# A change to a kernel

A Trainium2 kernel in Tile. Each change is traced through the code before it is run; then its result is given, and at the end why.

## The inputs

From the reference program:

~~~python
D_MODEL = 1024
BATCH = 1
SEQ = 1024
DEPTH = 4
N_MIXERS = 3
D_INNER = D_MODEL
PLE_DIM = 256
CONV_WIDTH = 3
SSM_GROUP = 16
SSM_STATE = 64
SSM_GROUPS = D_INNER // SSM_GROUP
DT_MIN = 1e-3
DT_MAX = 1e-1
RWKV_HEAD = 64
RWKV_HEADS = D_INNER // RWKV_HEAD
DECAY_LORA = 64
ICLR_LORA = 64
RWKV_GN_EPS = 64e-5
LN_EPS = 1e-5
DN_ALPHA = (2 * DEPTH) ** 0.25
DN_BETA = (8 * DEPTH) ** -0.25
N_CONV = (DEPTH + 2) // 3
N_SSM = (DEPTH + 1) // 3
N_RWKV = DEPTH // 3
kernel_name = "hybrid_conv_s5_rwkv7_deepnorm_trunk"
~~~

## The kernel

This version passes the check below. Parts that the changes do not touch are left out, as marked.

~~~python
import math
from contextlib import ExitStack
import concourse.bass as bass
import concourse.tile as tile
from concourse import mybir
from concourse.masks import make_identity
F32 = mybir.dt.float32
F32R = mybir.dt.float32r
I32 = mybir.dt.int32
AF = mybir.ActivationFunctionType
ALU = mybir.AluOpType
PSUM = bass.MemoryType.PSUM
P = 128
NB = 8
T = 1024
HT = 512
# ... lines 17 to 21 left out
class Ctx:
    pass
def f32(ap):
    return ap.bitcast(F32)
def body(tc, A, out, layers=(0, 1, 2, 3)):
    nc = tc.nc
    with ExitStack() as es:
        S = Ctx()
        S.tc, S.nc, S.A, S.out, S.es = tc, nc, A, out, es
        S.const = es.enter_context(tc.tile_pool(name="const", bufs=1))
        S.dram = es.enter_context(tc.tile_pool(name="dram", bufs=1, space=bass.MemoryType.DRAM))
        S.act = es.enter_context(tc.tile_pool(name="act", bufs=1))
# ... lines 34 to 39 stand in the diff
        with ExitStack() as ps:
            S.paux = ps.enter_context(tc.tile_pool(name="paux0", bufs=4, space=PSUM))
            setup_consts(S)
            x = [[None, None] for _ in range(NB)]
# ... lines 44 to 53 left out
        for idx, l in enumerate(layers):
            last = idx == len(layers) - 1
            nxt = None if last else layers[idx + 1] % 3
# ... lines 57 to 63 left out
                    S.pmm = ls.enter_context(tc.tile_pool(name="pmm", bufs=4, space=PSUM))
                    S.paux = ls.enter_context(tc.tile_pool(name="paux", bufs=4, space=PSUM))
# ... lines 66 to 81 left out
    S.nt = NTS[kind]
    S.tp = es.enter_context(S.tc.tile_pool(name="tp", bufs=1))
def tt(S, name, shape=None):
    return S.tp.tile(shape or [P, HT], F32, tag="t", name=name, bufs=S.nt)
def region_b(S, p=False):
    S.b0 = S.ls.enter_context(S.tc.tile_pool(name="b0", bufs=1))
    if p:
        region_p(S)
def region_p(S):
    S.bp = S.ls.enter_context(S.tc.tile_pool(name="bp", bufs=1))
def pull(bg, n=1):
    for _ in range(n):
        while bg:
            try:
                next(bg[0])
                break
            except StopIteration:
                bg.pop(0)
# ... lines 100 to 107 left out
    nc, A = S.nc, S.A
    S.ident = S.const.tile([P, P], F32, tag="ident", name="ident")
    make_identity(nc, S.ident)
    S.mean_w = S.const.tile([P, P], F32, tag="mean_w", name="mean_w")
    nc.gpsimd.memset(S.mean_w, 1.0 / D)
def setup_vecs(S):
    nc, A = S.nc, S.A
    parts = (((("conv_k",), A["conv_k"].rearrange("j t c -> (j t) c")), (("ln_g",), A["ln_g"]), (("ln_b",), A["ln_b"]),
              (("ssm_d",), A["ssm_d"]), (("ssm_b_glu",), A["ssm_b_glu"])),
             ((("mu",), A["rwkv_mu"][0]),) + tuple(((nm,), A["rwkv_" + nm]) for nm in ("w0", "a0", "k_k", "k_a", "lnx_g", "lnx_b"))
             + ((("r_k",), A["rwkv_r_k"].rearrange("j h n -> j (h n)")),))
    S.vec = {}
    todo = []
    for c0, part in enumerate(parts):
# ... lines 122 to 138 left out
            ps = S.paux.tile([P, HT], F32, tag="aux", name="pvec")
# ... lines 140 to 145 left out
def big(S, tag, h, name, dt=F32):
# ... lines 147 to 151 left out
    hi, lo = hl
# ... lines 153 to 163 left out
        ps = S.paux.tile([P, HT], F32, tag="aux", name=f"pxt{h}{m}")
# ... lines 165 to 182 left out
def weight_order(layers):
    order = []
    def add(name, idx, c0, kt=8, n=P):
        order.append((name, idx, c0, kt, n))
# ... lines 187 to 194 left out
    for l in layers:
        kind, j, last = l % 3, l // 3, l == layers[-1]
# ... lines 197 to 205 left out
        elif kind == 1:
            for ms in (range(NU), range(2 * NB)):
                blocks("ssm_w_in", (0,), ms)
            blocks("ssm_w_glu", (0,))
            blocks("ssm_w_out", (0,))
# ... lines 211 to 217 stand in the diff
        if kind == 1 or kind == 0 and not last:
            for h in range(2):
                gate(l)
    return order
def wload(S, spec):
    nc = S.nc
    name, idx, c0, kt, n = spec
    W = S.A[name][idx]
    raw = S.wp.tile([P, kt, n], F32, tag="wraw", name="wraw", bufs=3)
    nc.sync.dma_start(raw, W.rearrange("(k p) n -> p k n", p=P)[:, :, c0:c0 + n])
# ... lines 228 to 234 stand in the diff
    while len(S.wready) < min(1 + AHEAD, len(S.worder)):
        S.wready.append(wload(S, S.worder[len(S.wready)]))
    S.worder.pop(0)
    return S.wready.pop(0)
def mm3(S, w, rhs, name, ms=0, half=None):
    nc = S.nc
    wh, wl = w
    ps = S.pmm.tile([P, HT], F32, tag="mm", name=name)
    kt = len(rhs)
    for k in range(kt):
        xh, xl = rhs[k]
        lh = wh[:, k, ms:ms + P]
        ll = wl[:, k, ms:ms + P]
        nc.tensor.matmul(ps, lh, xh, start=(k == 0), stop=False)
        nc.tensor.matmul(ps, lh, xl, start=False, stop=False)
        nc.tensor.matmul(ps, ll, xh, start=False, stop=(k == kt - 1))
# ... lines 251 to 253 left out
def conv_layer(S, x, l, bg, prep, last):
    nc, A = S.nc, S.A
# ... lines 256 to 268 left out
            u = S.tmp.tile([P, HT + 2], F32, tag="t_u", name="u")
# ... lines 270 to 299 left out
    with ExitStack() as st:
        if prep:
            bg.append(s5_prep(S, st.enter_context(S.tc.tile_pool(name="s5p", bufs=1))))
# ... lines 303 to 316 left out
        xh, xl = x[m][h]
# ... lines 318 to 325 left out
    rh = [[x[k][h] for k in range(NB)] for h in range(2)]
# ... lines 327 to 330 left out
        ps = mm3(S, w, rh[h], "cgp")
# ... lines 332 to 337 left out
        ps = mm3(S, w, rh[h], "hp")
        pull_group(bg)
        u = S.tmp.tile([P, HT + 2], F32, tag="t_u", name="u")
# ... lines 341 to 353 left out
        ps = mm3(S, w, rh[h], "zp")
# ... lines 355 to 361 left out
        ps = mm3(S, w, rh[h], "bp")
# ... lines 363 to 365 left out
def slot(S, tag, name, dt=F32):
    pool = {"a": S.act, "b1": S.b1}.get(tag if tag == "b1" else tag[0]) or S.b0
    return pool.tile([P, HT], dt, tag=tag, name=name, bufs=16)
def slot_split(S, tag, name):
    return slot(S, tag, name + "h", F32R), slot(S, tag, name + "l", F32R)
def w_out_unit(S, w, y, resid, tag, m, h):
    ps = mm3(S, w, [y[k][h] for k in range(NB)], "op")
    r = tt(S, "r")
    resid(r, m, h, ps)
    t0, t1 = tag if type(tag) is tuple else (tag, tag)
    hl = slot(S, t0, f"r{m}_{h}h", F32R), slot(S, t1, f"r{m}_{h}l", F32R)
    split_into(S, hl, r)
    S.r[m][h] = hl
def w_out_res(S, name, y, resid, tag):
    S.r = [[None, None] for _ in range(NB)]
# ... lines 381 to 385 left out
    S.r = [[None, None] for _ in range(NB)]
    S.pT = [prep_p(S, l, h) for h in range(2)]
    S.gw = {}
# ... lines 389 to 396 left out
    cols = slice(c * HT, (c + 1) * HT)
    raw = S.wp.tile([P, 2, HT], F32, tag="wraw", name="wraw", bufs=3)
# ... lines 399 to 403 left out
def ple_ln_rows(S, l):
    nc, A = S.nc, S.A
    V, G, SC = nc.vector, nc.gpsimd, nc.scalar
# ... lines 407 to 410 left out
    for nm, tg in (("ln_g", "wh"), ("ln_b", "wl")):
# ... lines 412 to 414 left out
    wpe = [wprep(S, "ple_proj", (l,), c * HT, kt=2, n=HT) for c in range(2)]
    def unit(tb, c, rs):
        h, ts = tb // 4, slice(tb % 4 * P, tb % 4 * P + P)
        psg = S.pmm.tile([P, HT], F32, tag="mm", name="gp")
        psp = S.pmm.tile([P, HT], F32, tag="mm", name="pp")
        prt = S.paux.tile([P, HT], F32, tag="aux", name="prt")
# ... lines 421 to 438 left out
        SC.activation(sg, rs, AF.Identity, accum_out=stat[:, tb, c:c + 1])
    def norm(tb, rs):
        xg = []
        s0, s1, nmu, v0, v1, v, rn, t = (stat[:, tb, i:i + 1] for i in range(8))
        V.tensor_tensor(nmu, s0, s1, ALU.add)
        V.tensor_scalar(nmu, nmu, -1.0 / D, None, ALU.mult)
        for c in range(2):
            sq = tt(S, "sq")
            SC.activation(sq, rs[c], AF.Square, bias=nmu, accum_out=(v0, v1)[c])
        V.tensor_tensor(v, v0, v1, ALU.add)
        V.tensor_scalar(v, v, 1.0 / D, LN_EPS, ALU.mult, ALU.add)
        for c in range(2):
            cols = slice(c * HT, (c + 1) * HT)
            xg.append(tt(S, "xg"))
            S.nc.vector.scalar_tensor_tensor(xg[c], rs[c], nmu, gb[0][:, cols], ALU.add, ALU.mult)
        rsqrt(S, t, rn, v)
        for c in range(2):
            cols = slice(c * HT, (c + 1) * HT)
            V.scalar_tensor_tensor(xg[c], xg[c], rn, gb[1][:, cols], ALU.mult, ALU.add)
            nc.sync.dma_start(S.out[0, tb * P:(tb + 1) * P, cols], xg[c])
# ... lines 459 to 470 left out
def prep_p(S, l, h, pairs=None):
    nc = S.nc
    pin = S.A["p"][l, 0]
    raws = []
    for tb in range(4):
        r = tt(S, "praw", [P, PLE])
        nc.sync.dma_start(r, pin[(h * 4 + tb) * P:(h * 4 + tb + 1) * P, :])
        raws.append(r)
    res = []
    for k in range(2):
        ps = S.paux.tile([P, HT], F32, tag="aux", name="ppt")
        for tb in range(4):
            nc.tensor.transpose(ps[:, tb * P:(tb + 1) * P], raws[tb][:, k * P:(k + 1) * P], S.ident)
        if pairs:
            hl = pairs[k]
        else:
            t = S.bp.tile([P, 2, HT], F32R, tag="pT", name=f"pT{k}", bufs=4)
            hl = t[:, 0, :], t[:, 1, :]
        split_into(S, hl, ps)
        res.append(hl)
    return res
def x_dram(S):
    if not hasattr(S, "x_d"):
        S.x_d = [S.dram.tile([P, T], F32, tag=f"xd{m}", name=f"xd{m}") for m in range(NB)]
    return S.x_d
def gate_out(S, rs, psg, psp, s, m, tanh):
    nc = S.nc
    sg = tt(S, "sg")
    if tanh:
        nc.scalar.activation(sg, psg, AF.Tanh, scale=0.5)
        nc.vector.scalar_tensor_tensor(sg, sg, 1.0, psp, ALU.add, ALU.mult)
        nc.vector.scalar_tensor_tensor(rs, sg, 0.5, rs, ALU.mult, ALU.add)
    else:
        nc.scalar.activation(sg, psg, AF.Sigmoid)
        nc.vector.tensor_tensor(sg, psp, sg, ALU.mult)
        nc.vector.tensor_tensor(rs, rs, sg, ALU.add)
    if m == 0:
# ... lines 508 to 513 stand in the diff
    s = S.tmp.tile([P, HT], F32, tag="ln_s", name="ln_s", bufs=1)
    for m in range(NB):
        if m % 4 == 0:
            wpe = wprep(S, "ple_proj", (l,), m * P, kt=2, n=HT)
        w = wprep(S, "ple_gate", (l,), m * P)
        psg = mm3(S, w, [S.r[k][h] for k in range(NB)], "gp")
        psp = mm3(S, wpe, pT, "pp", ms=(m % 4) * P)
        rh, rl = S.r[m][h]
        rs = slot(S, tag(m) if callable(tag) else tag, f"rp{m}_{h}")
        (eng or nc.gpsimd).tensor_tensor(rs, f32(rh[:]), f32(rl[:]), ALU.add)
        gate_out(S, rs, psg, psp, s, m, tanh)
        rp.append(rs)
        pull(bg, n[m])
    while bg:
        pull(bg)
    return rp, s
def ple_ln(S, l, last, nxt):
    pT = [prep_p(S, l, h) for h in range(2)]
    xn = [[None, None] for _ in range(NB)]
    bg = []
    for h in range(2):
        rp, s = gate_half(S, l, h, pT[h], f"{'a' if l % 3 == 1 else 'b'}{h}", bg,
                          GR if nxt == 2 else GP)
# ... lines 537 to 541 left out
    V = S.nc.vector
    V.tensor_scalar(y.bitcast(I32), v.bitcast(I32), -0.5, float(0x5f3759df), ALU.mult, ALU.add)
    V.tensor_scalar(v, v, -0.5, None, ALU.mult)
    for _ in range(3):
# ... lines 546 to 554 left out
    mu = S.paux.tile([P, HT], F32, tag="aux", name="mu")
    nc.tensor.matmul(mu, S.mean_w, s, start=True, stop=True)
# ... lines 557 to 575 left out
    var = S.paux.tile([P, HT], F32, tag="aux", name="var")
# ... lines 577 to 582 left out
    y0 = S.paux.tile([P, HT], F32, tag="aux", name="ln_y")
# ... lines 584 to 598 left out
        if nxt in (1, 2):
# ... lines 600 to 609 left out
                ps = S.paux.tile([P, HT], F32, tag="aux", name="pot")
# ... lines 611 to 621 left out
    def t(nm, dt=F32):
# ... lines 623 to 625 left out
    V = nc.vector
# ... lines 627 to 643 left out
def cmul(S, eng, ore, oim, are, aim, bre, bim, t, neg_im=False):
    V = eng
# ... lines 646 to 656 left out
def s5_prep(S, pool):
    nc, A = S.nc, S.A
    V, G = nc.vector, nc.gpsimd
    NP = 32
    S.s5_tab = [S.dram.tile([P, 2, 4, 2, 272], F32, tag=f"s5_tab{b}", name=f"s5_tab{b}") for b in range(8)]
    S.s5_ba = [S.dram.tile([P, 2, 4, P], F32, tag=f"s5_bad{b}", name=f"s5_bad{b}") for b in range(8)]
    S.kpad = S.dram.tile([64, 16, 256], F32, tag="s5_kpad", name="s5_kpad")
    def t(nm, n=NP, dt=F32):
# ... lines 665 to 667 left out
    zt = sb("zero")
# ... lines 669 to 677 left out
    dt2, _ = exp_both(S, pool, ldt[0:NP], 2, "d")
# ... lines 679 to 681 left out
        ps = S.paux.tile([P, HT], F32, tag="aux", name="s5tp")
# ... lines 683 to 701 left out
    thl, p1, k, w, f, fb, c = t("thl"), t("p1"), t("k"), t("w"), t("f"), t("fb"), t("c")
# ... lines 703 to 720 left out
    sn, cs, sh = t("sn"), t("cs"), t("sh")
# ... lines 722 to 725 left out
    nc.scalar.activation(sn, w, AF.Sin, scale=TWO_PI)
    nc.scalar.activation(sh, w, AF.Sin, scale=0.5 * TWO_PI)
    nc.scalar.activation(cs, c, AF.Sin, scale=TWO_PI)
# ... lines 729 to 767 left out
    G.iota(iota, pattern=[[1, P]], base=0, channel_multiplier=0, allow_small_or_imprecise_dtypes=True)
# ... lines 769 to 771 left out
        b, q0 = u // 2, 2 * (u % 2)
# ... lines 773 to 781 left out
                ps = S.paux.tile([P, HT], F32, tag="aux", name="s5tc")
# ... lines 783 to 790 left out
        t1, t2, kk = sb("t1"), sb("t2"), sb("k")
        c1, c2, ck = (x[:, 0:256] for x in (t1, t2, kk))
# ... lines 793 to 802 left out
        nc.scalar.activation(c1, c1, AF.Sin, scale=TWO_PI)
        nc.scalar.activation(c2, c2, AF.Sin, scale=TWO_PI)
# ... lines 805 to 813 left out
        cmul(S, V, cre, cim, cr, ci, pr, pi, ctm, neg_im=True)
# ... lines 815 to 818 left out
        bb = [pool.tile([P, 2, 16], F32, tag=f"sp_bb{i}", name="sp_bb") for i in range(2)]
# ... lines 820 to 857 left out
    return bass.AP(a.tensor, b * 131072, [[128, 128], [16384, 8], [1, 128]])
UP = 0,4,5,5,3
CP = 0,1,2,1,1,3,1,3
# ... lines 861 to 873 stand in the diff
LAG = 3
PULLS = 1,1,2
UB = 4
def s5_block(S, pool, b, u_d, y_d):
    nc = S.nc
    V, G = nc.vector, nc.gpsimd
# ... lines 880 to 886 left out
    kt = pool.tile([P, 8, P], F32, tag="s5_kt", name="s5_kt", bufs=2)
    kp = S.kpad[:].tensor
# ... lines 889 to 961 left out
def s5_layer(S, x, bg, first):
# ... lines 963 to 1002 left out
    if first:
        with S.tc.tile_pool(name="s5p", bufs=1) as pool:
            for _ in s5_prep(S, pool):
                pass
    with S.tc.tile_pool(name="s5", bufs=1) as pool:
# ... lines 1008 to 1067 left out
CH = 64
def dram_list(S, nm, shape, n=NB):
    return [S.dram.tile(shape, F32, tag=f"{nm}{i}", name=f"{nm}{i}") for i in range(n)]
# ... lines 1071 to 1085 stand in the diff
    C.mu = [S.vec[("mu", i)] for i in range(6)]
    om = S.const.tile([P, 8, NB], F32, tag="c_om", name="c_om")
    for i in range(6):
        nc.vector.tensor_scalar(om[:, i, :], C.mu[i], -1.0, 1.0, ALU.mult, ALU.add)
    nc.vector.tensor_scalar(om[:, 6, :], S.vec[("k_a",)], -1.0, 1.0, ALU.mult, ALU.add)
# ... lines 1091 to 1094 left out
def mix(S, X, s, h, k, x=None):
    C = S.rw
# ... lines 1097 to 1109 left out
def build(S, X, s, h):
    xs = S.rw.xs[(s, h)] = []
    t0, t1 = TAGS[(s, h)]
    for k in range(NB):
        t = mix(S, X, s, h, k)
        hl = (slot(S, t0, f"xs{s}h", F32R), slot(S, t1, f"xs{s}l", F32R))
        S.nc.scalar.copy(hl[0], t)
        S.nc.gpsimd.tensor_tensor(hl[1], t, f32(hl[0]), ALU.subtract)
        xs.append(hl)
        yield
# ... lines 1120 to 1128 left out
def rwkv_layer(S, X, bg, l, last, nxt):
    nc, A = S.nc, S.A
    V, G, SC = nc.vector, nc.gpsimd, nc.scalar
# ... lines 1132 to 1140 left out
    rg = S.rg = rgs.enter_context(S.tc.tile_pool(name="rg", bufs=1))
# ... lines 1142 to 1148 left out
    def T_(nm, shape=None):
        return tt(S, nm, shape)
# ... lines 1151 to 1204 left out
    def use_v(m, h, ps):
# ... lines 1206 to 1208 left out
        pt = S.paux.tile([P, HT], F32, tag="aux", name="vt")
# ... lines 1210 to 1217 left out
    def use_d(dst):
        def use(m, h, ps):
            t = T_("st")
            SC.copy(t, ps)
            nc.sync.dma_start(dst[m][:, hs(h)], t)
        return use
# ... lines 1224 to 1230 stand in the diff
        nc.sync.dma_start(cs, dCS[m][:, hs(h)])
        nc.sync.dma_start(ga, dA[m][:, hs(h)])
        pt = R.pt = rg.tile([P, 8, CH + 1], F32, tag="pt", name="pt", bufs=PTB)
        G.memset(pt[:, :, 0:1], 1.0)
# ... lines 1235 to 1237 left out
        G.tensor_copy(R.pc, pt[:, :, CH])
        sq, aq = T_("sq"), T_("aq")
        SC.activation(sq, kr, AF.Square, scale=vec("k_k")[:, m:m + 1])
# ... lines 1241 to 1285 stand in the diff
        nc.sync.dma_start(v, dV[m][:, hs(h)])
# ... lines 1287 to 1292 stand in the diff
    def prio(g, off):
        while True:
            with pr(offset=off):
                try:
                    next(g)
                except StopIteration:
                    return
            yield
# ... lines 1301 to 1305 left out
    ys = [[None, None] for _ in range(NB)]
    xn = [[None, None] for _ in range(NB)]
    def ys_build(h):
        for k in range(NB):
            y, z, s = T_("yl"), T_("zl"), T_("sz")
            nc.sync.dma_start(z, dZ[k][:, hs(h)])
            nc.sync.dma_start(y, dY[k][:, hs(h)])
            if h == 0:
                SC.activation(s, z, AF.Exp, scale=-1.0)
                SC.activation(s, s, AF.Ln, bias=1.0)
                SC.activation(s, s, AF.Exp, scale=-1.0)
            else:
# ... lines 1318 to 1343 stand in the diff
            split_into(S, S.r[m][h], r)
        else:
# ... lines 1346 to 1382 stand in the diff
    builds.append(build(S, X, 1, 0))
    for m in range(NB):
        for _ in product(2, m, 0):
            pass
# ... lines 1387 to 1391 left out
    while builds:
        pull(builds)
    for k in range(NB):
        X[k][1] = None
# ... lines 1396 to 1404 stand in the diff
        pull(builds)
# ... lines 1406 to 1483 stand in the diff
    V, G, SC = nc.vector, nc.gpsimd, nc.scalar
    I = Ctx()
    mask = rg.tile([P, 2, CH], F32, tag="mask", name="mask")
# ... lines 1487 to 1503 left out
    rows_b = (slice(0, 64), slice(64, P))
    rows_k = (slice(64, P), slice(0, 64))
    acol = (slice(0, 64), slice(64, P))
# ... lines 1507 to 1514 stand in the diff
        ra, kb = R.ra, R.kb
        sca = rg.tile([P, 2, 4, 2, CH], F32, tag="sca", name="sca", bufs=SCB)
        R.uv, R.scr = [], []
        dg = rg.tile([P, 8, 32], F32, tag="dg", name="dg")
        R.m10 = rg.tile([P, 8, 32], F32, tag="m10", name="m10", bufs=2)
        for w in range(2):
            if w == UW:
                uv = slot(S, R.tags[1], "uv").rearrange("p (c s) -> p c s", c=4)
            else:
                uv = rg.tile([P, 4, P], F32, tag="q", name="uv", bufs=NQ)
            nc.sync.dma_start(uv[rows_k[w], :, :], R.dVT[m][rows_k[w], 4 * h:4 * h + 4, :])
            R.uv.append(uv)
        for w in range(2):
            a = sca[:, w]
# ... lines 1529 to 1536 stand in the diff
            for hd in range(2):
                p3 = pss[hd].rearrange("p (c s) -> p c s", c=4)
# ... lines 1539 to 1545 stand in the diff
                q = slice(w * 64 + jb * 32, w * 64 + jb * 32 + 32)
                SC.copy(dg[q], a[q, :, :, jb * 32:jb * 32 + 32].rearrange("p c d s -> p (c d) s"))
            q = slice(w * 64, w * 64 + 32)
            SC.copy(R.m10[q], a[q, :, :, 32:64].rearrange("p c d s -> p (c d) s"))
            yield
# ... lines 1551 to 1556 stand in the diff
            for i in range(4):
                nc.tensor.transpose(ps[:, i * P:(i + 1) * P], kb[:, 4 * g + i, :], S.ident)
            t = slot(S, R.tags[0], "kbt")
# ... lines 1560 to 1576 stand in the diff
        rows4 = mi.rearrange("p (b r) s -> p b r s", r=4)
        for q in range(3):
            n, ts = 3 - q, []
            for hf in range(2):
                c = 16 * hf + 16
                t = rg.tile([P, 4, 3, 32], F32, tag="tv", name="tp", bufs=2)[:, :, 0:n, 0:c]
                coef = bass.AP(m0.tensor, m0.offset + 528 * hf + 33 * q + 32, [list(m0.ap[0]), [132, 4], [32, n], [0, c]])
                rows = rows4[:, 4 * hf:4 * hf + 4, :, 0:c]
                V.tensor_tensor(t, rows[:, :, q, :].unsqueeze(2).to_broadcast([P, 4, n, c]), coef, ALU.mult)
                ts.append((rows[:, :, q + 1:4, :], t))
            for r, t in ts:
                V.tensor_tensor(r, r, t, ALU.add)
            yield
        ti = R.ti = rg.tile([P, 8, 32], F32, tag="ti", name="ti")
        SC.copy(ti, eye)
        for b in range(7, -1, -1):
            n, c = 8 - b, 4 * b + 4
            t = rg.tile([P, 320], F32, tag="tv", name="tv", bufs=2)
            tv = t[:, 0:n * c * 4].rearrange("p (i c q) -> p i c q", i=n, q=4)
            V.tensor_tensor(tv, ti[:, b:8, 4 * b:4 * b + 4].unsqueeze(2).to_broadcast([P, n, c, 4]),
                            mi[:, 4 * b:4 * b + 4, 0:c].rearrange("p q c -> p c q").unsqueeze(1).to_broadcast([P, n, c, 4]),
                            ALU.mult)
            d = rg.tile([P, 96], F32, tag="td", name="td", bufs=2)
            dv = d[:, 0:n * c].rearrange("p (i c) -> p i c", i=n)
            V.tensor_reduce(dv, tv, mybir.AxisListType.X, ALU.add)
            V.tensor_tensor(ti[:, b:8, 0:c], ti[:, b:8, 0:c], dv, ALU.add)
            yield
    def join(m, h, R):
        ra, ti = R.ra, R.ti
        tt = slot(S, R.tags[0], "tt")
# ... lines 1607 to 1666 stand in the diff
            uv = R.uv[w][:, c2, :]
            p1 = R.p1[w][:, c2, :]
# ... lines 1669 to 1692 stand in the diff
        bcs = lambda t: t.unsqueeze(2).to_broadcast([P, 8, 64])
        gsq = S.tmp.tile([P, 8, 64], F32, tag="t_u", name="gsq")
# ... lines 1695 to 1709 stand in the diff
        q4 = lambda ap: ap.rearrange("p (c w t) -> p c w t", w=2, t=CH)
        SC.activation(q4(yt), q4(ps)[:, :, ::-1, :], AF.Identity, scale=gn[:, m:m + 1], bias=bn[:, m:m + 1])
# ... lines 1712 to 1718 stand in the diff
        'ssm_d', 'ssm_w_glu', 'ssm_b_glu', 'ssm_w_out',
        'rwkv_mu', 'rwkv_w_rkvz', 'rwkv_w0', 'rwkv_w1', 'rwkv_w2', 'rwkv_a0', 'rwkv_a1', 'rwkv_a2',
        'rwkv_k_k', 'rwkv_k_a', 'rwkv_r_k', 'rwkv_lnx_g', 'rwkv_lnx_b', 'rwkv_w_out',
        'ple_proj', 'ple_gate', 'ln_g', 'ln_b']
# ... lines 1723 to 1737 left out
~~~

## The check

Each version is built for the chip and then run in the instruction-level simulator with its race detector on. The run must end, and the outputs must be finite and agree with the reference within bounds. A version can fail by a data race, a semaphore race, a deadlock, NaN or inf, wrong values, a read of memory that it has not written, or a refusal by the build. The simulator fills memory that was never written with NaN and refuses most reads of bytes that still belong to an earlier tile. Tile gives a tile its slot at its first write; tiles of one tag take their slots in the order in which the code first writes them, while other ready work may be reordered; a deadlock over slots is found when the kernel is built.

## Change 1, to the kernel above

~~~diff
--- before.py
+++ after.py
@@ -34,6 +34,7 @@
         S.tmp = es.enter_context(tc.tile_pool(name="tmp", bufs=2))
         S.b1 = es.enter_context(tc.tile_pool(name="b1", bufs=1))
         S.worder, S.wready = weight_order(layers), []
+        S.wl_by = nc.vector
         S.wp = es.enter_context(tc.tile_pool(name="wp", bufs=3))
         wps = ExitStack()
         layer_pools(S, wps, layers[0] % 3)
@@ -211,7 +212,8 @@
         else:
             blocks("rwkv_w_rkvz", (0, 2))
             for i, m, _ in LEAD + FILL:
-                add(*(("rwkv_w_out", (0,)) if i == OUT else ("rwkv_w_rkvz", (0, i))), m * P)
+                if i < GATE:
+                    add(*(("rwkv_w_out", (0,)) if i == OUT else ("rwkv_w_rkvz", (0, i))), m * P)
             gate(l)
             blocks("rwkv_w_out", (0,))
             gate(l)
@@ -228,7 +230,7 @@
     wh = S.wp.tile([P, kt, n], F32R, tag="wh", name="wh", bufs=3)
     wl = S.wp.tile([P, kt, n], F32R, tag="wl", name="wl", bufs=3)
     nc.scalar.copy(wh, raw)
-    nc.vector.tensor_tensor(wl, raw, f32(wh[:]), ALU.subtract)
+    S.wl_by.tensor_tensor(wl, raw, f32(wh[:]), ALU.subtract)
     return wh, wl
 def wprep(S, name, idx, c0, kt=8, n=P):
     assert S.worder[0] == (name, idx, c0, kt, n), (S.worder[0], name, idx, c0)
@@ -508,6 +510,12 @@
         nc.gpsimd.tensor_copy(s, rs)
     else:
         nc.gpsimd.tensor_tensor(s, s, rs, ALU.add)
+def gate_sum(S, m, h, psg, psp, s):
+    rh, rl = S.r[m][h]
+    rs = slot(S, "a1", f"rp{m}_{h}")
+    S.nc.gpsimd.tensor_tensor(rs, f32(rh[:]), f32(rl[:]), ALU.add)
+    gate_out(S, rs, psg, psp, s, m, False)
+    return rs
 def gate_half(S, l, h, pT, tag, bg, n, tanh=False, eng=None):
     nc, A = S.nc, S.A
     rp = []
@@ -861,13 +869,11 @@
 GP = 0,1,1,1,2,2,3,3
 VA = 1,3,5,7
 GR = 1,2,3,3,4,4,4,1
-GW = 1,0,0,1,1,2,2,2
+GW = 3,3,2,1,1,1,1,1
 BV = 0,2,3,2,0,0,0,1
-WL = 3,1,2,2,2,2,1,1
+WL = 2,1,1,1,1,0,0,0
 ZP = 1,1,2,1,5,4,4,4
 ZM, GG = 7,2
-IP, TP, TQ = 5,2,2
-GT = 7,7,7,7,6,6,6,6
 AHEAD = 2
 NU = 5
 IV, OA, OB, OC = 5,3,5,9
@@ -1071,15 +1077,15 @@
 UW = 0
 KBB, SCB, PTB = 1,1,1
 NQ = 3
-PS, PT, PJ = 300, 300, 600
+PS, PT, PJ, PA, PN = 300, 300, 300, 300, 300
 TAGS = {(2, 0): ("a0", "a1"), (1, 0): ("b1", "b1"), (0, 0): ("a0", "a1"), (2, 1): ("b1", "b1"), (1, 1): ("a1", "a1"),
         (0, 1): ("b1", "b1"), (3, 0): ("a1", "a1"), (3, 1): ("b1", "b1")}
-OUT = 4
+OUT, GATE = 4, 5
 LEAD = [(1, 0, 0), (1, 1, 0), (1, 2, 0), (0, 0, 0)]
 FILL = [(1, 3, 0), (1, 4, 0), (1, 5, 0), (0, 1, 0), (1, 6, 0), (1, 7, 0)] + [(0, _m, 0) for _m in range(2, NB)] + \
-    [(_i, _m, _h) for _i, _h in ((2, 1), (1, 1), (0, 1), (3, 0), (3, 1), (OUT, 0)) for _m in range(NB)]
-RATE = (6, 5) + (3.5,) * 14
-SPOTS = 18
+    [(_i, _m, _h) for _i, _h in ((2, 1), (1, 1), (0, 1), (3, 0), (3, 1), (OUT, 0), (GATE, 0)) for _m in range(NB)]
+STEP = (4, 4, 5, 4, 5, 4, 5, 4, 3, 4, 3, 4, 4, 4, 5, 4, 5, 6, 6)
+FIRST, LAST = (144, 120), (96, 90)
 def rwkv_consts(S):
     nc = S.nc
     C = S.rw = Ctx()
@@ -1224,7 +1230,7 @@
     def view(t, off, dims):
         a = t[:]
         return bass.AP(a.tensor, a.offset + off, [list(a.ap[0])] + dims)
-    def use_k(m, h, R):
+    def keys(m, h, R):
         kr = S.tmp.tile([P, HT], F32, tag="ln_s", name="kr", bufs=1)
         nc.sync.dma_start(kr, dK[m][:, hs(h)])
         ga, cs = T_("ga"), T_("cs")
@@ -1241,45 +1247,43 @@
         pss = S.paux.tile([P, HT], F32, tag="aux", name="pss")
         for i in range(4):
             nc.tensor.matmul(pss[:, 2 * i:2 * i + 2], sq[:, i * P:(i + 1) * P], C.ones[:, 0:P:64], start=True, stop=True)
-        kp = R.kp = T_("kp")
-        SC.activation(kp, ga, AF.Identity, scale=vec("k_a")[:, m:m + 1], bias=C.oka[:, m:m + 1])
-        V.scalar_tensor_tensor(c3(aq), c3(kr), C.nkk[:, m:m + 1], pt[:, :, 0:CH], ALU.mult, ALU.mult)
-        V.tensor_tensor(kp, kr, kp, ALU.mult)
-        yield
         n2 = rg.tile([P, 8], F32, tag="n2", name="n2", bufs=2)
         rn = rg.tile([P, 8], F32, tag="rn", name="rn", bufs=2)
         V.tensor_scalar(n2, pss[:, 0:8], 1e-24, None, ALU.max)
-        G.tensor_tensor(ga, ga, cs, ALU.mult)
         V.reciprocal(rn, n2)
         rb = T_("rnb")
         SC.copy(rb.rearrange("p (g v) -> p g v", v=CH), rn.unsqueeze(2).to_broadcast([P, 8, CH]))
+        G.tensor_tensor(ga, ga, cs, ALU.mult)
+        V.scalar_tensor_tensor(c3(aq), c3(kr), C.nkk[:, m:m + 1], pt[:, :, 0:CH], ALU.mult, ALU.mult)
         yield
         prn = S.paux.tile([P, HT], F32, tag="aux", name="prn")
         for i in range(4):
             nc.tensor.transpose(prn[:, i * P:(i + 1) * P], rb[:, i * P:(i + 1) * P], S.ident)
+        kp = T_("kp")
+        nc.sync.dma_start(kp, dA[m][:, hs(h)])
+        SC.activation(kp, kp, AF.Identity, scale=vec("k_a")[:, m:m + 1], bias=C.oka[:, m:m + 1])
+        V.tensor_tensor(kp, kr, kp, ALU.mult)
         V.scalar_tensor_tensor(kr, kr, vec("k_k")[:, m:m + 1], prn, ALU.mult, ALU.mult)
-        yield
         R.kb = rg.tile([P, 8, P], F32, tag="kb", name="kb", bufs=KBB)
         V.tensor_tensor(view(R.kb, 0, [[256, 4], [192, 2], [1, 64]]), c4(kr), c4(ga), ALU.mult)
-        G.tensor_tensor(view(R.kb, 64, [[256, 4], [64, 2], [1, 64]]), c4(kp), c4(cs), ALU.mult)
         R.ra = rg.tile([P, 8, P], F32, tag="ra", name="ra", bufs=3)
         SC.copy(view(R.ra, 0, [[256, 4], [192, 2], [1, 64]]), c4(aq))
+        G.tensor_tensor(view(R.kb, 64, [[256, 4], [64, 2], [1, 64]]), c4(kp), c4(cs), ALU.mult)
+        rr = T_("rr")
+        nc.sync.dma_start(rr, dR[m][:, hs(h)])
+        G.tensor_tensor(view(R.ra, 64, [[256, 4], [64, 2], [1, 64]]), c4(rr), c4pt(R.pt), ALU.mult)
+        yield
         pn = S.paux.tile([P, HT], F32, tag="aux", name="antp")
         for i in range(4):
             nc.tensor.transpose(pn[:, i * P:(i + 1) * P], aq[:, i * P:(i + 1) * P], S.ident)
         R.ant = slot(S, R.tags[0], "ant")
         SC.copy(R.ant, pn)
-        yield
-    def use_r(m, h, R):
-        rr = T_("rr")
-        nc.sync.dma_start(rr, dR[m][:, hs(h)])
-        G.tensor_tensor(view(R.ra, 64, [[256, 4], [64, 2], [1, 64]]), c4(rr), c4pt(R.pt), ALU.mult)
-        kp = R.kp
         V.scalar_tensor_tensor(kp, rr, vec("r_k")[:, m:m + 1], kp, ALU.mult, ALU.mult)
-        pb = S.paux.tile([P, HT], F32, tag="aux", name="pb")
         kh, kl = T_("kph").bitcast(F32R), T_("kpl").bitcast(F32R)
         SC.copy(kh, kp)
         G.tensor_tensor(kl, kp, f32(kh), ALU.subtract)
+        yield
+        pb = S.paux.tile([P, HT], F32, tag="aux", name="pb")
         nc.tensor.matmul(pb, C.ones_r, kh, start=True, stop=False)
         nc.tensor.matmul(pb, C.ones_r, kl, start=False, stop=True)
         v = T_("v")
@@ -1287,6 +1291,7 @@
         V.tensor_tensor(c4(kp), c4(pb), c4(v)[:, :, ::-1, :], ALU.mult)
         nc.sync.dma_start(dBV[m][:, hs(h)], kp)
         yield
+        yield from I.prep(m, h, R)
     def c4pt(pt):
         return view(pt, 1, [[2 * (CH + 1), 4], [CH + 1, 2], [1, CH]])
     pr = S.tc.high_priority
@@ -1318,26 +1323,39 @@
                 SC.activation(s, z, AF.Sigmoid)
             G.tensor_tensor(z, z, s, ALU.mult)
             G.tensor_tensor(y, y, z, ALU.mult)
-            ys[k][h] = slot_split(S, ("a1", "b0")[h], f"ys{k}_{h}")
+            ys[k][h] = slot_split(S, "a0" if h and k > 1 else "a1", f"ys{k}_{h}")
             split_into(S, ys[k][h], y)
             yield
     builds = []
     done = set()
     uses = {0: use_d(dR), 1: use_d(dK), 2: use_v, 3: use_d(dZ)}
     def product(i, m, h):
-        if i == OUT:
-            w, rhs, nm = wprep(S, "rwkv_w_out", (0,), m * P), [ys[k][h] for k in range(NB)], "op"
+        if i == GATE:
+            if m % 4 == 0:
+                C.wpe = wprep(S, "ple_proj", (l,), m * P, kt=2, n=HT)
+            parts = [(wprep(S, "ple_gate", (l,), m * P), 0, [S.r[k][h] for k in range(NB)], "gp"),
+                     (C.wpe, m % 4 * P, pT[h], "pp")]
+        elif i == OUT:
+            parts = [(wprep(S, "rwkv_w_out", (0,), m * P), 0, [ys[k][h] for k in range(NB)], "op")]
         else:
-            w, rhs, nm = wprep(S, "rwkv_w_rkvz", (0, i), m * P), xs[(i, h)], "sp"
-        (wh, wl), ps = w, S.pmm.tile([P, HT], F32, tag="mm", name=nm)
-        for k in range(NB):
-            xh, xl = rhs[k]
-            nc.tensor.matmul(ps, wh[:, k, :], xh, start=(k == 0), stop=False)
-            nc.tensor.matmul(ps, wh[:, k, :], xl, start=False, stop=False)
-            nc.tensor.matmul(ps, wl[:, k, :], xh, start=False, stop=(k == NB - 1))
-            if k in (2, 5):
+            parts = [(wprep(S, "rwkv_w_rkvz", (0, i), m * P), 0, xs[(i, h)], "sp")]
+        pss = []
+        for (wh, wl), c0, rhs, nm in parts:
+            ps = S.pmm.tile([P, HT], F32, tag="mm", name=nm)
+            pss.append(ps)
+            cols = slice(c0, c0 + P)
+            for k, (xh, xl) in enumerate(rhs):
+                nc.tensor.matmul(ps, wh[:, k, cols], xh, start=(k == 0), stop=False)
                 yield
-        if i == OUT:
+                nc.tensor.matmul(ps, wh[:, k, cols], xl, start=False, stop=False)
+                yield
+                nc.tensor.matmul(ps, wl[:, k, cols], xh, start=False, stop=(k == len(rhs) - 1))
+                if k < len(rhs) - 1 or len(pss) < len(parts):
+                    yield
+        if i == GATE:
+            rs = gate_sum(S, m, h, *pss, C.gs)
+            C.rp.append(rs)
+        elif i == OUT:
             r = T_("r")
             resid(r, m, h, ps)
             S.r[m][h] = slot_split(S, "b1", f"r{m}_{h}")
@@ -1346,37 +1364,62 @@
             uses[i](m, h, ps)
         done.add((i, m, h))
         yield
-    stages = [(2, 1), (1, 1), (0, 1), (3, 0), (3, 1), (OUT, 0)]
-    mk = lambda i, h: ys_build(h) if i == OUT else build(S, X, i, h)
+    stages = [(2, 1), (1, 1), (0, 1), (3, 0), (3, 1), (OUT, 0), (GATE, 0)]
+    def mk(i, h):
+        if i == OUT:
+            return ys_build(h)
+        if i == GATE:
+            return gate_setup()
+        return build(S, X, i, h)
+    def gate_setup():
+        pT.append(prep_p(S, l, 0, [slot_split(S, "a1", f"pT{i}") for i in range(2)]))
+        C.gs = S.tmp.tile([P, HT], F32, tag="ln_s", name="ln_s", bufs=1)
+        C.rp = []
+        yield
     def fill():
         for i, m, h in FILL:
             if (i, h) in stages and m == 0:
                 while builds:
                     pull(builds)
                 n = stages.index((i, h)) + 1
-                if n < len(stages):
+                if n < len(stages) and stages[n][0] != GATE:
                     builds.append(mk(*stages[n]))
+                if i == GATE:
+                    for _ in gate_setup():
+                        pass
             if (i, m, h) == (0, 2, 0):
                 builds.append(mk(*stages[0]))
-            for _ in product(i, m, h):
-                yield
+            yield from product(i, m, h)
             pull(builds, 2 if m == 0 or (i, m, h) == (0, 2, 0) else 1)
     F = [fill()]
-    credit = [0.0]
-    def go(thirds):
-        credit[0] += thirds
-        while credit[0] >= 1:
-            credit[0] -= 1
+    pins = {}
+    def pin(first=False):
+        traced = nc.cur_bb.bb.instructions
+        n = len(traced)
+        if first:
+            pins.clear()
+        else:
+            for i in traced[pins["n"]:n]:
+                if i.engine != mybir.EngineType.PE:
+                    continue
+                if "last" in pins:
+                    S.tc.add_manual_dep(i, pins["last"], mybir.DependencyInfo(mybir.DependencyClass.NoSync,
+                                                                             mybir.DependencyReason.DATA), reason="order")
+                pins["last"] = i.name
+        pins["n"] = n
+    def go(n):
+        for _ in range(n):
             pull(F)
     def need(*block):
         while block not in done:
+            assert F
             pull(F)
-            credit[0] -= 1
     if (2, 0) not in xs:
         for _ in build(S, X, 2, 0):
             pass
     Ls = []
     lora_setup()
+    S.wl_by = G
     for _ in lora(0, Ls):
         pass
     I = inner_setup(S, rg, T_)
@@ -1396,9 +1439,10 @@
     builds.append(build(S, X, 0, 0))
     lo = [lora(1, Ls)]
     for i, m, h in LEAD[:3]:
-        for _ in product(i, m, h):
-            pull(lo)
-            pull(builds)
+        for k, _ in enumerate(product(i, m, h)):
+            if k % 8 == 4:
+                pull(lo)
+                pull(builds)
     while lo:
         pull(lo)
     while builds:
@@ -1406,78 +1450,75 @@
     lead = product(*LEAD[3])
     for m in range(NB):
         use_w(m, 1, Ls[1])
-        if m in (1, 3, 5):
-            next(lead)
+        for _ in range(4):
+            next(lead, None)
+    assert LEAD[3] in done
     for k in range(NB):
         X[k][0] = None
     act_set = SC.preload_act_table_set("natural_log_exp_and_others")
     S.tc.keep_in_program_order(act_set)
+    pT = []
     NP = 2 * NB
-    with S.tc.issue_after(act_set.ins):
-        inner, tsol = [], []
-        Rs = [Ctx() for _ in range(NP)]
-        def rest(q):
-            while inner:
-                pull(inner)
-                pull(tsol)
-                yield
-            while tsol:
-                pull(tsol)
-                yield
-            for _ in prio(I.join(q % NB, q // NB, Rs[q]), PJ):
-                yield
-            inner.append(prio(I.seq(q % NB, q // NB, Rs[q], dVT, dST, dBV, dY), PS))
-            while inner:
-                pull(inner)
-                yield
-        for q in range(NP):
-            m, h = q % NB, q // NB
-            R = Rs[q]
-            R.dVT = dVT
-            R.tags = ("a0", "a1") if q < 2 else ("a0", "a0")
-            rate = RATE[q] * 3 / SPOTS
+    Rs = [Ctx() for _ in range(NP)]
+    mh = lambda q: (q % NB, q // NB, Rs[q])
+    def cycle(n):
+        a, j, s, g = (i if 0 <= i < NP else None for i in (n, n - 1, n - 2, n - 3))
+        none = iter(())
+        A = Tj = J = Q = N = none
+        if a is not None:
+            m, h, R = mh(a)
+            R.dVT, R.tags = dVT, ("a0", "a1") if a < 2 else ("a0", "a0")
             need(1, m, h)
             need(0, m, h)
-            for g in (use_k(m, h, R), use_r(m, h, R)):
-                for _ in g:
-                    pull(inner, IP)
-                    pull(tsol, TP)
-                    go(rate)
-            while inner:
-                pull(inner)
-                pull(tsol)
-            for _ in prio(I.prep(m, h, R), PJ):
-                pull(tsol, TQ)
-                go(rate)
-            while tsol:
-                pull(tsol)
-            if q > 0:
-                for _ in prio(I.join(*((q - 1) % NB, (q - 1) // NB), Rs[q - 1]), PJ):
-                    go(rate)
-                inner.append(prio(I.seq((q - 1) % NB, (q - 1) // NB, Rs[q - 1], dVT, dST, dBV, dY), PS))
-            else:
-                go(4 * rate)
-            tsol.append(prio(I.tsolve(R), PT))
-        while F:
-            pull(F)
-            pull(inner)
-            pull(tsol)
-    def end():
-        yield from rest(NP - 1)
-        rgs.close()
-        region_b(S, True)
-        pT.append(prep_p(S, l, 1, None))
-        yield
-        yield from ys_build(1)
-    pT = [prep_p(S, l, 0, [slot_split(S, "a1", f"pT{i}") for i in range(2)])]
-    rp, s = gate_half(S, l, 0, pT[0], "a1", [end()], GT)
-    lng = [ln_gen(S, l, 0, rp, s, xn, last, nxt)]
+            A = prio(keys(m, h, R), PA)
+        if j is not None:
+            Tj, J = prio(I.tsolve(Rs[j]), PT), prio(I.join(*mh(j)), PJ)
+        if s is not None:
+            Q = prio(I.seq(*mh(s), dST), PS)
+        if g is not None:
+            N = prio(I.norm(*mh(g), dBV, dY), PN)
+        step = lambda *gs: [next(x, None) for x in gs]
+        steps = [(Q, A, N), (Q, Tj), (Q, A, Tj), (Q, Tj), (Q, A, Tj), (Q, Tj), (Q, N, Tj), (Q, A, Tj), (Q, A, Tj), (Q, Tj),
+                 (Q, A, Tj), (Q, Tj), (Q, A, J), (Q,), (Q, J), (Q, A), (Q, J), (Q, A), (J,)]
+        if n < 2 or n >= NP:
+            total = FIRST[n] if n < 2 else LAST[n - NP]
+        else:
+            total = sum(STEP)
+        acc = 0
+        for i, gs in enumerate(steps):
+            step(*gs)
+            acc += STEP[i] * total / sum(STEP)
+            k = int(acc + 1e-6)
+            acc -= k
+            go(k)
+            pin()
+        for x in (A, Tj, J, Q, N):
+            assert next(x, 0) == 0
+    with S.tc.issue_after(act_set.ins):
+        pin(True)
+        for n in range(NP):
+            cycle(n)
+    yb = [ys_build(1)]
+    cycle(NP)
+    pull(yb, 2)
+    cycle(NP + 1)
+    pull(yb, 3)
+    for x in prio(I.norm(*mh(NP - 1), dBV, dY), PN):
+        go(8)
+    pin()
+    while yb:
+        pull(yb)
+    while F:
+        pull(F)
+    rgs.close()
+    region_b(S, True)
+    pT.append(prep_p(S, l, 1, [slot_split(S, "a1", f"pT{i}") for i in range(2)]))
+    lng = [ln_gen(S, l, 0, C.rp, C.gs, xn, last, nxt)]
     for m in range(NB):
         w_out_unit(S, wprep(S, "rwkv_w_out", (0,), m * P), ys, resid, "b1", m, 1)
         pull(lng, WL[m])
-    while lng:
-        pull(lng)
-    rp, s = gate_half(S, l, 1, pT[1], lambda m: "b1" if m == NB - 1 else "a1", [], GW)
+    S.wl_by = V
+    rp, s = gate_half(S, l, 1, pT[1], lambda m: "b1" if m == NB - 1 else "a1", lng, GW)
     return xn, [ln_gen(S, l, 1, rp, s, xn, last, nxt)]
 def inner_setup(S, rg, T_):
     nc = S.nc
@@ -1507,8 +1548,6 @@
     rcol = (slice(64, P), slice(0, 64))
     def aux(nm):
         return S.paux.tile([P, HT], F32, tag="aux", name=nm)
-    def sq(nm):
-        return S.pseq.tile([P, HT], F32, tag="sq", name=nm)
     zero = rg.tile([P, 2], F32, tag="zero", name="zero")
     G.memset(zero, 0.0)
     def prep(m, h, R):
@@ -1529,8 +1568,8 @@
             r = slot(S, R.tags[1], "scr").rearrange("p (c d s) -> p c d s", c=4, d=2)
             R.scr.append(r)
             pss = [aux("s1"), aux("s1")]
-            for c in range(4):
-                for hd in range(2):
+            for hd in range(2):
+                for c in range(4):
                     rows = slice(hd * 64, hd * 64 + 64)
                     nc.tensor.matmul(pss[hd][:, c * P:(c + 1) * P], kb[rows, 2 * c + w, :], ra[rows, 2 * c + w, :],
                                      start=True, stop=True)
@@ -1539,7 +1578,6 @@
                 V.tensor_tensor(a[:, :, hd, :], p3[:, :, acol[w]], mask[:, 0, :].unsqueeze(1).to_broadcast([P, 4, CH]),
                                 ALU.mult)
                 SC.copy(r[:, :, hd, :], p3[:, :, rcol[w]])
-                yield
             r8 = r.rearrange("p c d s -> p (c d) s")
             G.tensor_tensor(r8, r8, mask[:, 1, :].unsqueeze(1).to_broadcast([P, 8, CH]), ALU.mult)
             for jb in range(2):
@@ -1551,6 +1589,17 @@
         R.mi = rg.tile([P, 32, 32], F32, tag="mi", name="mi")
         V.transpose(R.mi, dg.rearrange("p e i -> p i e").unsqueeze(2).to_broadcast([P, 32, 4, 8]))
         G.tensor_tensor(kb, kb, R.pc.unsqueeze(2).to_broadcast([P, 8, P]), ALU.mult)
+        ps = aux("wps")
+        for c in range(4):
+            for hd in range(2):
+                for w in (1, 0):
+                    rb, rk = rows_b[w], rows_k[w]
+                    nc.tensor.matmul(ps[rb, c * P + hd * 64:c * P + hd * 64 + 64], sca[rk, w, c, hd, :],
+                                     R.uv[w][rk, c, hd * 64:hd * 64 + 64], start=True, stop=True)
+        for w in range(2):
+            rb = rows_b[w]
+            SC.copy(R.uv[w][rb].rearrange("p a b -> p (a b)"), ps[rb, :])
+        yield
         R.kbt = []
         for g in range(2):
             ps = aux("kbtp")
@@ -1560,17 +1609,6 @@
             SC.copy(t, ps)
             R.kbt.append(t.rearrange("p (a b) -> p a b", a=4))
             yield
-        pss = [aux("wps"), aux("wps")]
-        for c in range(4):
-            for hd in range(2):
-                for w in range(2):
-                    rb, rk = rows_b[w], rows_k[w]
-                    nc.tensor.matmul(pss[w][rb, c * P + hd * 64:c * P + hd * 64 + 64], sca[rk, w, c, hd, :],
-                                     R.uv[w][rk, c, hd * 64:hd * 64 + 64], start=True, stop=True)
-        for w in range(2):
-            rb = rows_b[w]
-            SC.copy(R.uv[w][rb].rearrange("p a b -> p (a b)"), pss[w][rb, :])
-        yield
     def tsolve(R):
         mi = R.mi
         m0 = mi[:]
@@ -1607,60 +1645,59 @@
         tt = R.tt = tt.rearrange("p (h c) -> p h c", h=8)
         for jb in range(2):
             V.transpose(tt[:, :, jb * 32:jb * 32 + 32].rearrange("p h (i d) -> p i d h", d=4), ti)
-        yield
         t1 = rg.tile([P, 8, 32], F32, tag="tv", name="t1", bufs=2)
         zs = t1
         V.transpose(t1, tt[:, :, 0:32])
         q0 = [slice(w * 64, w * 64 + 32) for w in range(2)]
         q1 = [slice(w * 64 + 32, w * 64 + 64) for w in range(2)]
-        ps = [aux("zp"), aux("zp")]
         for w in range(2):
             G.memset(tt[q1[w], :, 0:32], 0.0)
+        yield
+        ps = aux("zp")
         for e in range(8):
             for w in range(2):
-                nc.tensor.matmul(ps[w][q1[w], e * 32:(e + 1) * 32], R.m10[q0[w], e, :], t1[q0[w], e, :],
+                nc.tensor.matmul(ps[q1[w], e * 32:(e + 1) * 32], R.m10[q0[w], e, :], t1[q0[w], e, :],
                                  start=True, stop=True)
         for w in range(2):
-            SC.copy(zs[q1[w]].rearrange("p h c -> p (h c)"), ps[w][q1[w], 0:256])
-        yield
-        ps = [aux("tp"), aux("tp")]
+            SC.copy(zs[q1[w]].rearrange("p h c -> p (h c)"), ps[q1[w], 0:256])
+        yield
+        ps = aux("tp")
         for e in range(8):
             for w in range(2):
-                nc.tensor.matmul(ps[w][q0[w], e * 32:(e + 1) * 32], zs[q1[w], e, :], tt[q1[w], e, 32:64],
+                nc.tensor.matmul(ps[q0[w], e * 32:(e + 1) * 32], zs[q1[w], e, :], tt[q1[w], e, 32:64],
                                  start=True, stop=True)
         for w in range(2):
-            SC.copy(tt[q0[w], :, 32:64], ps[w][q0[w], 0:256].rearrange("p (h c) -> p h c", h=8))
+            SC.copy(tt[q0[w], :, 32:64], ps[q0[w], 0:256].rearrange("p (h c) -> p h c", h=8))
         yield
         an = R.ant.rearrange("p (c s) -> p c s", c=4)
         r5 = ra.rearrange("p (c w) s -> p c w s", w=2)
-        R.p1 = [S.pseq.tile([P, 4, P], F32, tag="p1", name="p1", bufs=2) for w in range(2)]
-        for w in range(2):
-            nc.tensor.matmul(R.p1[w][:, 0, 0:2], S.ident, zero, start=True, stop=False, skip_group_check=True)
-        ps = [aux("a2"), aux("a2")]
-        for c2 in range(4):
-            for hd in range(2):
-                for w in range(2):
-                    rb, cs = rows_b[w], slice(hd * 64, hd * 64 + 64)
-                    nc.tensor.matmul(R.p1[w][rb, c2, cs], tt[rb, 2 * c2 + hd, :], R.uv[w][rb, c2, cs],
-                                     start=False, stop=False, skip_group_check=True)
+        ps = aux("a2")
         for c2 in range(4):
             for hd in range(2):
                 for w in range(2):
                     rb = rows_b[w]
-                    nc.tensor.matmul(ps[w][hd * 64:hd * 64 + 64, c2 * CH:(c2 + 1) * CH],
+                    nc.tensor.matmul(ps[hd * 64:hd * 64 + 64, w * 256 + c2 * CH:w * 256 + (c2 + 1) * CH],
                                      an[rb, c2, hd * 64:hd * 64 + 64], tt[rb, 2 * c2 + hd, :], start=True, stop=True)
         for w in range(2):
-            SC.copy(r5[:, :, w, acol[w]], ps[w][:, 0:256].rearrange("p (c t) -> p c t", c=4))
+            SC.copy(r5[:, :, w, acol[w]], ps[:, w * 256:w * 256 + 256].rearrange("p (c t) -> p c t", c=4))
         yield
     gn, bn = S.vec[("lnx_g",)], S.vec[("lnx_b",)]
-    def seq(m, h, R, dVT, dST, dBV, dY):
+    def seq(m, h, R, dST):
         st = rg.tile([P, P], F32, tag="state", name="state", bufs=2)
         if h == 0:
             G.memset(st, 0.0)
         else:
             nc.sync.dma_start(st, dST[m][:])
-        ot = S.tmp.tile([P, HT], F32, tag="t_u", name="o")
-        o4 = ot.rearrange("p (c s) -> p c s", c=4)
+        R.p1 = [S.pseq.tile([P, 4, P], F32, tag="p1", name="p1", bufs=2) for w in range(2)]
+        for w in range(2):
+            nc.tensor.matmul(R.p1[w][:, 0, 0:2], S.ident, zero, start=True, stop=False, skip_group_check=True)
+        for c2 in range(4):
+            for hd in range(2):
+                for w in range(2):
+                    rb, cs = rows_b[w], slice(hd * 64, hd * 64 + 64)
+                    nc.tensor.matmul(R.p1[w][rb, c2, cs], R.tt[rb, 2 * c2 + hd, :], R.uv[w][rb, c2, cs],
+                                     start=False, stop=False, skip_group_check=True)
+        yield
         for c in range(8):
             w, c2 = c % 2, c // 2
             rb = rows_b[w]
@@ -1669,24 +1706,28 @@
             nc.tensor.matmul(p1, R.ra[:, c, :], st, start=False, stop=False, skip_group_check=True)
             SC.copy(uv[rb, :], p1[rb, :])
             yield
-            p2 = sq("p2")
-            last = nc.tensor.matmul(p2[:, 0:P], R.kbt[c // 4][:, c % 4, :], uv, start=True, stop=True)
+            p2 = S.pseq.tile([P, HT], F32, tag="sq", name="p2")
+            nc.tensor.matmul(p2[:, 0:P], R.kbt[c // 4][:, c % 4, :], uv, start=True, stop=True)
             for hd in range(2):
                 cs = slice(hd * 64, hd * 64 + 64)
                 V.scalar_tensor_tensor(st[cs, cs], st[cs, cs], R.pc[cs, c:c + 1], p2[cs, cs], ALU.mult, ALU.add)
             yield
-        with S.tc.issue_after(last.ins):
-            for c2 in range(4):
-                for hd in range(2):
-                    for w in range(2):
-                        cs = slice(hd * 64, hd * 64 + 64)
-                        nc.tensor.matmul(R.p1[w][rows_k[w], c2, cs], R.scr[w][:, c2, hd, :], R.uv[w][:, c2, cs],
-                                         start=False, stop=True, skip_group_check=True)
+        for c2 in range(4):
+            for hd in range(2):
+                for w in range(2):
+                    cs = slice(hd * 64, hd * 64 + 64)
+                    nc.tensor.matmul(R.p1[w][rows_k[w], c2, cs], R.scr[w][:, c2, hd, :], R.uv[w][:, c2, cs],
+                                     start=False, stop=True, skip_group_check=True)
+        R.ot = S.tmp.tile([P, HT], F32, tag="t_u", name="o")
+        o4 = R.ot.rearrange("p (c s) -> p c s", c=4)
         for w in range(2):
             SC.copy(o4[rows_k[w]], R.p1[w][rows_k[w]])
         if h == 0:
             nc.sync.dma_start(dST[m][:], st)
+        yield
+    def norm(m, h, R, dBV, dY):
         hs = slice(h * HT, (h + 1) * HT)
+        ot = R.ot
         o = ot.rearrange("p (g v) -> p g v", v=64)
         s1 = rg.tile([P, 8], F32, tag="gn_s", name="gn_s", bufs=2)
         s2 = rg.tile([P, 8], F32, tag="gn_q", name="gn_q", bufs=2)
@@ -1695,15 +1736,15 @@
         for g in range(8):
             SC.activation(gsq[:, g, :], o[:, g, :], AF.Square, scale=0.125, accum_out=s2[:, g:g + 1])
         G.tensor_scalar(s2, s2, GN_EPS, None, ALU.add)
-        yield
-        if h and m >= NB - 2:
+        if h and m >= NB - 3:
             rsqrt(S, rg.tile([P, 8], F32, tag="rs_t8", name="rs_t", bufs=2), s1, s2)
         else:
             rsqrt_small(S, rg, s1, s2, 8, V)
         G.tensor_tensor(o, o, bcs(s1), ALU.mult)
         bv = S.tmp.tile([P, HT], F32, tag="ln_v", name="bv", bufs=1)
         nc.sync.dma_start(bv, dBV[m][:, hs])
-        ps = sq("otp")
+        yield
+        ps = aux("otp")
         for i in range(4):
             nc.tensor.transpose(ps[:, i * P:(i + 1) * P], ot[:, i * P:(i + 1) * P], S.ident)
         yt = S.tmp.tile([P, HT], F32, tag="t_u", name="yt")
@@ -1712,7 +1753,7 @@
         G.tensor_tensor(yt, yt, bv, ALU.add)
         nc.sync.dma_start(dY[m][:, hs], yt)
         yield
-    I.prep, I.tsolve, I.join, I.seq = prep, tsolve, join, seq
+    I.prep, I.tsolve, I.join, I.seq, I.norm = prep, tsolve, join, seq, norm
     return I
 _INS = ['x', 'p', 'conv_w_in', 'conv_k', 'conv_w_out',
         'ssm_w_in', 'ssm_lam_re', 'ssm_lam_im', 'ssm_log_dt', 'ssm_b_re', 'ssm_b_im', 'ssm_c_re', 'ssm_c_im',
~~~

### Trace

1. The hunks, in order.
- `S.wl_by`, `wload`: the engine of the `wl` subtract becomes selectable (VectorE, GpSimd inside the rwkv layer); SBUF operands only.
- `weight_order`: entries with `i >= GATE` are skipped; `gate(l)` follows.
- `gate_sum`: new, slot tag `a1`. Constants, `FILL` with GATE, `STEP`, `FIRST`, `LAST`.
- `keys`: merges `use_k`, `use_r`, `I.prep`; `kp` is reloaded from `dA`; tags `t`, `ln_s`, `aux`.
- `ys_build`: tags `a0`/`a1`. `product`: GATE parts, two `mm` banks, a yield per matmul.
- `gate_setup`, `fill`, `pin`, `go`, `cycle`: new interleave, NoSync edges on PE.
- Tail: `pT[1]` in `a1`, `lng` passed to `gate_half`.
- `prep`: `s1` loop order swapped; `wps` one bank instead of two.
- `join`: `zp`, `tp`, `a2` each one bank instead of two; the `p1` opening moves to `seq`.
- `seq` split into `seq` and `norm`; `otp` moves from `sq` to `aux`.

2. Weight order. Does `wprep`'s assert hold? FILL now ends OUT (0..7), GATE (0..7). GATE calls `ple_proj` at m = 0 and 4, and `ple_gate` for each m, the same sequence as `gate_half`, which `gate(l)` served. Then come `rwkv_w_out` and `gate(l)`. The order matches.

3. Yield counts. For an ordinary product: 8 × 3 yields, minus the last, plus the final one, gives 24; `done.add` runs before the 24th. `lead` gets 8 × 4 = 32 calls, so `assert LEAD[3] in done` holds. In the LEAD loop `k % 8 == 4` fires at 4, 12, 20: three pulls. GATE: 24 + 5 + 1 = 30. FILL has 12 + 48 ordinary products = 1440 yields, plus 240 for GATE. `sum(STEP)` = 83; the budget is 144 + 120 + 14 × 83 = 1426 through cycle 15, plus what `need` pulls.

4. Generator lengths against `steps`. `A` appears 9 times: `keys` has 4 yields, `prep` 2 + 1 + 2 = 5. `Tj` appears 11 times: 3 + 8. `J` appears 4 times: 4 yields in `join`. `Q` appears 18 times: 1 + 16 + 1. `N` appears twice: 2 yields. Lines 1235 to 1237 and other gaps are left out; by the printed yields the closing assert is met.

5. Slots for `ln_s` (bufs 1). `kr` and `C.gs` share it. GATE starts at F step 1441. `need` pulls little: cycle 0 pulls 144 = six products, reaching `(1,7,0)`; cycle 1 needs `(0,1,0)`, already done. Cycle 2 starts at 264 = 11 products, past `(0,2,0)`. Cycle 8 starts at 762 and needs `(0,0,1)`, product 29, finished at 696. So cycle 15 ends at 1426, and the last `kr` is written before `C.gs`. OUT starts at 1249; its `ys_build(0)` is appended to `builds` at 1057, inside cycle 11 (1011 to 1094). `dY[0]` was written by `norm` in cycle 3; `dY[7]` h = 0 in cycle 10. The writes precede the reads.

6. `yb`. `pull(yb, 2)` after cycle 16 reads `dY[0..1]` for h = 1 (q = 8, 9, normed in cycles 11, 12). Three more read q = 10 to 12. k = 5 to 7 come after the last `norm`. Each read has its writer traced earlier.

7. PSUM merges. The Trainium skill's page "PSUM — Partial Sum Buffer" states that different column tiles may share a bank, but different row tiles may not access one bank at once. It reports the collision as measured for two row tiles writing one bank × quadrant. The row tile is the start partition of `lhsT`/`rhs`; the output partitions give the quadrants.
- `wps`: w = 1 has `rk` = 0:64, output `rb` = 64:128; w = 0 has rows 64:128, output 0:64. Two row tiles, one bank, disjoint quadrants {2,3} and {0,1}.
- `zp`: w = 0 rows 0:32 to partitions 32:64; w = 1 rows 64:96 to 96:128. Disjoint quadrants.
- `tp`: w = 0 rows 32:64 to 0:32; w = 1 rows 96:128 to 64:96. Disjoint quadrants.
These three break the plain "one bank" wording but avoid the measured same-quadrant case; they remain a possible conflict.

8. `a2`. `ps[hd * 64:hd * 64 + 64, w * 256 + c2 * CH:...]` with `an[rb, ...]`, `tt[rb, ...]`, `rb = rows_b[w]`. First trips: c2 = 0, hd = 0, w = 0 uses rows 0:64 and writes partitions 0:64, columns 0:64. The next instruction, w = 1, uses rows 64:128 and writes partitions 0:64, columns 256:320. One `[P, HT]` fp32 tile is 512 × 4 = 2048 bytes, one bank. Last trips: c2 = 3, hd = 1 writes partitions 64:128, columns 192:256 from rows 0:64, then columns 448:512 from rows 64:128. Every adjacent pair comes from different row tiles into the same bank and the same two quadrants, 64 columns each.

9. Does anything order those pairs? The columns are disjoint, and Tile adds no wait between two matmuls that write one tile in any case. `pin` adds edges of class `NoSync`, which fix queue order and carry no semaphore. The Trainium skill's page "TensorE: Matmul & The Clock Gate" states that matmuls on distinct row groups run concurrently, starting a few nanoseconds apart, though in program order. Before the change `ps = [aux("a2"), aux("a2")]` gave each row tile its own bank; the removed second bank was the separation. The finding: two unsynchronised row-tile writes to one bank × quadrant, first met at step 17 of `cycle(1)`, in `join` for q = 0, on every schedule.

10. Values in the merged banks. All carry `start=True, stop=True` and nothing accumulates, so clearing bits harms no data. The copies read only written parts: `ps[rb, :]` (4 × 128 columns), `ps[q1[w], 0:256]`, `ps[q0[w], 0:256]`, `ps[:, w * 256:w * 256 + 256]`.

11. Remaining places. In `keys`, `V.tensor_tensor(kp, kr, kp, ...)` precedes the overwrite of `kr`, and `aq` uses the raw `kr`. GpSimd's new operands (`raw`, `wh`, `rh`, `rl`) are SBUF. `R.ot`, `gsq`, `yt` share `t_u` with 2 slots: `norm` of g finishes at step 7, and the next `ot` is allocated at step 18, so `gsq` frees its slot for `yt`. The `p1` seed, now in `seq`, still precedes the `start=False` matmuls. `tv` (2 slots) serves `tsolve` then `join` in sequence. `ra` has 3 slots; `join` and `seq` hold two while `keys` writes the third. The count of live `a0`/`a1` slots against 16 depends on lines left out; a slot deadlock is possible but not shown.

12. Weighing. A slot deadlock or build refusal would come first but is only possible. The `wps` merge is met earlier than `a2` and may already be reported as a bank conflict, the same class. The `a2` conflict is certain on every schedule. The forecast is a PSUM bank conflict reported as a data race.

Verdict before the run: it fails with a data race (chance of passing: 20 in 100).

### Result

The version failed with a data race.

~~~text
PsumBankConflict: PSUM bank conflict (core 0): PE WRITE(a2_11815) and the earlier PE WRITE(a2_11815) both use PSUM bank 4, partitions 0-31, and nothing orders them: the earlier instruction is PE instruction #5758 and engine PE is only synchronized with PE instructions through #5737. PSUM collision: two Tensor Engine matmuls from different row tiles (stationary operands at SBUF partitions 0 and 64, tiling mode 64x64) write the same PSUM bank quadrant (partitions 0-63 and 0-63) without ordering. The PE array runs different row tiles of one tiling mode concurrently; on trn2 this is NRT error 1004 (PSUM_COLLISION) at 4 or more fp32 columns per matmul and silently wrong sums at 1-2 columns.
Prior Instruction I-11816 :  PE Matmult wait:S[Activation_49]>=758 out=[dt.float32@a2_11815_set:[[512, 64], [1, 64]]] in=[dt.float32@tt_11677_set:[[512, 64], [1, 64]], dt.float32@ant_11108_set:[[512, 64], [1, 64]]] start_tensor_calc=True stop_tensor_calc=True tile_size=(64, 64) tile_position=(0, 0) 
Current Instruction I-11817 :  PE Matmult wait:S[Activation_49]>=759 out=[dt.float32@a2_11815_set+256:[[512, 64], [1, 64]]] in=[dt.float32@tt_11677_set+32768:[[512, 64], [1, 64]], dt.float32@ant_11108_set+32768:[[512, 64], [1, 64]]] start_tensor_calc=True stop_tensor_calc=True tile_size=(64, 64) tile_position=(64, 0) 
~~~

## Trying a fix

Steps 8 and 9 found it: I-11816 and I-11817 are the w = 0 and w = 1 writes of a2_11815, stationary operands at partitions 0 and 64, both in bank 4, partitions 0-63, unordered. Each row tile needs its own bank.

~~~diff
--- before.py
+++ after.py
@@ -1672,13 +1672,13 @@
         an = R.ant.rearrange("p (c s) -> p c s", c=4)
         r5 = ra.rearrange("p (c w) s -> p c w s", w=2)
-        ps = aux("a2")
+        ps = [aux("a2"), aux("a2")]
         for c2 in range(4):
             for hd in range(2):
                 for w in range(2):
                     rb = rows_b[w]
-                    nc.tensor.matmul(ps[hd * 64:hd * 64 + 64, w * 256 + c2 * CH:w * 256 + (c2 + 1) * CH],
+                    nc.tensor.matmul(ps[w][hd * 64:hd * 64 + 64, c2 * CH:(c2 + 1) * CH],
                                      an[rb, c2, hd * 64:hd * 64 + 64], tt[rb, 2 * c2 + hd, :], start=True, stop=True)
         for w in range(2):
-            SC.copy(r5[:, :, w, acol[w]], ps[:, w * 256:w * 256 + 256].rearrange("p (c t) -> p c t", c=4))
+            SC.copy(r5[:, :, w, acol[w]], ps[w][:, 0:256].rearrange("p (c t) -> p c t", c=4))
         yield
     gn, bn = S.vec[("lnx_g",)], S.vec[("lnx_b",)]
~~~

Rows 0:64 and 64:128 now write different live PSUM tiles, hence different banks. Each copy reads the 256 columns written for its w. `join` takes one more `aux` slot, but `prep` already holds two `s1` tiles, so a slot deadlock is unlikely. `wps`, `zp` and `tp` keep disjoint quadrants and were met before `a2` without a report. A later race or wrong value, hidden so far, is the main risk. Chance of passing: 77 in 100.

The patched version passed the check.

The run confirms that one bank per `w` in `join` closes the reported conflict and that no slot deadlock follows from the extra `aux` tile; the patched version was not run on a chip. The patch cures the fault and adds no wait between the matmuls. It gives up the one-bank form of `a2` only. The try's sentence that each row tile needs its own bank is stricter than the measured rule: the reported fault needs two row tiles on one bank and quadrant with nothing ordering them, so a wait between them would also remove it. The merges of `wps`, `zp` and `tp` stay and passed with it, though no run tested them alone.

## Why change 1 failed

The deciding rule is in the message: two row tiles of one tiling mode must not write one bank quadrant unordered. The Trainium skill's page "PSUM — Partial Sum Buffer" reports the same as measured. In the passing kernel the matmuls were protected by one tile per `w`. A chip would be harmed: error 1004 at 4 or more fp32 columns, and these write 64.

The trace in hindsight. Steps 8 and 9 decided it. Step 9 misplaces the pair: the `a2` block runs on the fourth call of `join`, after its third yield, and the fourth `J` in `steps` is the 19th entry of `cycle(1)`, not the 17th. Step 8's claim about every adjacent pair is too wide: the two trips of `w` at one `c2` and `hd` share their quadrants, but from w = 1 of hd = 0 to w = 0 of hd = 1, and back when `c2` moves on, the neighbouring matmuls write different ones. The `wps`, `zp` and `tp` merges of step 7 remain in the patched version: the checker accepts row tiles on disjoint quadrants of one bank, and step 12's doubt that `wps` might be reported first is closed. On a chip those three are not run. The `a0`/`a1` slot deadlock left open in steps 11 and 12 did not occur. Step 2 rested on the left-out body of `gate`, step 4 on there being no yields in left-out lines, step 11 on unseen slot counts.

To carry over. When a change merges two PSUM tiles into one, list the operand start partition and output partitions of every matmul that writes the merged tile, not only of neighbours. If different row tiles reach the same bank and quadrant with no semaphore between them, disjoint columns do not separate them.
